# A change to a kernel

A Trainium2 kernel in raw Bass. Each change is traced through the code before it is run; then its result is given, and at the end why.

## The inputs

From the reference program:

~~~python
D_MODEL = 1024
BATCH = 1
SEQ = 512
DEPTH = 1
GLA_HEADS = 4
GLA_DK = 128
GLA_DV = 256
GLA_GATE_RANK = 16
GLA_TAU = 16.0
GLA_CHUNK = 64
NSA_HEADS = 8
NSA_GROUPS = 2
NSA_REP = NSA_HEADS // NSA_GROUPS
NSA_DH = 64
NSA_CMP_LEN = 32
NSA_CMP_STRIDE = 16
NSA_SLC_LEN = 64
NSA_N_SEL = 16
NSA_WINDOW = 512
NSA_Q_BLOCK = 128
D_FF = 2816
RMS_EPS = 1e-6
NEG = -1e30
GLA_QK_W = GLA_HEADS * GLA_DK
GLA_V_W = GLA_HEADS * GLA_DV
NSA_Q_W = NSA_HEADS * NSA_DH
NSA_KV_W = NSA_GROUPS * NSA_DH
NSA_GATE_W = NSA_HEADS * 3
IN_SPLITS = (GLA_QK_W, GLA_QK_W, GLA_V_W, GLA_V_W, GLA_GATE_RANK,
             NSA_Q_W, NSA_KV_W, NSA_KV_W, NSA_KV_W, NSA_KV_W, NSA_KV_W, NSA_KV_W,
             NSA_GATE_W, D_MODEL, D_MODEL)
IN_WIDTH = 4 * GLA_QK_W // 2 + 2 * GLA_V_W + GLA_GATE_RANK + NSA_Q_W + 6 * NSA_KV_W + NSA_GATE_W + 2 * D_MODEL
GRID_W = 64
D_MIX = D_MODEL
D_CONV = D_MIX // 2
D_ATTN = D_MIX - D_CONV
HEAD_DIM = 64
N_HEADS = D_ATTN // HEAD_DIM
CONV_WIDTH = 31
def setup_inputs(seed=0):
    out = dict(first_inputs(seed))
    for name, value in second_inputs(seed + 1).items():
        if name != "x":
            out[name + "_2"] = value
    return out
def setup_inputs(seed=0):
    import zlib
    import numpy as np
    out = dict(_drawn_inputs(seed))
    spreads = {}
    factors = {'nsa_cmp_pe_k': 8.0,
     'norm1_g_2': 8.0,
     'q_norm_g_2': 8.0,
     'k_norm_g_2': 8.0,
     'rpb_2': 8.0,
     'dw_bias_2': 20.001,
     'conv_ln_g_2': 29.197,
     'conv_ln_b_2': 31.276,
     'norm2_g_2': 5.865}
    for name, (base, spread) in spreads.items():
        noise = np.random.default_rng([zlib.crc32(name.encode()), seed]).standard_normal(out[name].shape)
        drawn = base * np.exp(spread * noise) if base else spread * noise
        out[name] = jnp.asarray(drawn.astype(out[name].dtype))
    for name, factor in factors.items():
        out[name] = (out[name] * factor).astype(out[name].dtype)
    return out
~~~

## The kernel

This version passes the check below. Parts that the changes do not touch are left out, as marked.

~~~python
from contextlib import ExitStack
import numpy as np
import concourse.bass as bass
from concourse import mybir
ALU = mybir.AluOpType
ACT = mybir.ActivationFunctionType
F32 = mybir.dt.float32
F32R = mybir.dt.float32r
I32 = mybir.dt.int32
AX = mybir.AxisListType
P = 128
S = 512
TT = S // P
D = 1024
KD = D // P
FF = 2816
KF = FF // P
# ... lines 18 to 27 left out
GW, GR, NAC = 64, 8, 16
# ... lines 29 to 41 left out
CB = 8
CW = CB * P
FIRST, ROW = 16512, 512
NBANK = 4
class Phase:
    def __init__(self, name, nt, k, c0, t0, b0):
        self.name, self.nt, self.k, self.c0, self.t0, self.b0 = name, nt, k, c0, t0, b0
# ... lines 49 to 55 left out
    def chunk_of(self, tile, k):
        if self.k == CB // 2:
            return tile // 2, (tile % 2) * self.k + k
        return tile * (self.nc4 // 4) + k // CB, k % CB
# ... lines 60 to 68 left out
PH, NCHUNK, NTILE, NBLOCK = plan()
# ... lines 70 to 124 left out
def grid_bias(rpb):
    out = np.full((QC, GR, 3, NH, KC, GR), NEG, np.float32)
    for pat, i in enumerate((0, 1, 3)):
        for c in range(QC):
            col = QC * i + c
            first = min(max(col - NAC // 2, 0), GW - NAC)
            k0, b0 = first - KEY_BASE[i], first - col + NAC - 1
# ... lines 132 to 134 left out
def two_blocks_kernel(nc, A):
    with ExitStack() as ctx:
# ... lines 137 to 139 left out
        def sem(name):
            if name not in sems:
                sems[name] = ctx.enter_context(nc.semaphore(name))
            return sems[name]
# ... lines 144 to 148 left out
        xT = sb("xT", [P, KD, S])
        raw = sb("raw", [P, 2, CW])
        wH = sb("wH", [P, 2, CW], F32R)
        wL = sb("wL", [P, 2, CW], F32R)
# ... lines 153 to 207 left out
        with ExitStack() as ffn:
            fH = sb("fH", [P, KF, S], F32R, ffn)
            fL = sb("fL", [P, KF, S], F32R, ffn)
# ... lines 211 to 234 left out
        B = [ctx.enter_context(nc.psum_tensor(f"bank{i}", [P, S], F32)) for i in range(8)]
# ... lines 236 to 258 left out
        R_UNITS = (5, 3, 5, 3)
# ... lines 260 to 269 left out
        def in1_bank(t):
            return {4: 6, 5: 7, 6: 5, 7: 4}.get(t, t % NBANK)
        def gu1_bank(t):
            return {4: 6, 5: 7, 6: 5, 7: 4}.get(t, (PH["gu1"].t0 + t) % NBANK)
        block = ctx.enter_context(nc.Block())
        @block.sync
        def _(sp):
            def load(c_slot, c_wait, block0):
                if c_wait is not None:
                    sp.wait_ge(sem("w_lo"), c_wait)
                sp.dma_start(raw[:, c_slot, :], A["w"][:, bass.ds(block0 * P, CW)])\
                    .then_inc(sem(f"w_landed{c_slot}"), 16)
            def grid_bias(n):
                sp.dma_start(bmk[:, n // 2, (n % 2) * 4:(n % 2) * 4 + 4, :], A["bias"][:, n // 2, (n % 2) * 4:(n % 2) * 4 + 4, :])\
                    .then_inc(sem("bias_landed"), 16)
            for p in PH.values():
                n4 = p.nt // 4
                if p.c0 == 0:
                    def x_tile(kt):
                        sp.dma_start(xT[:, kt, :], A["x"][kt * P:(kt + 1) * P, :]).then_inc(sem(f"x_landed{kt}"), 16)
                    x_tile(0)
                    sp.dma_start(raw[:, 0, 0:HALF], A["w"][:, 0:HALF]).then_inc(sem("first_landed"), 16)
                    x_tile(1)
                    sp.dma_start(raw[:, 0, HALF:CW], A["w"][:, HALF:CW]).then_inc(sem("w_landed0"), 16)
                    load(1, None, p.starts4[1])
                    for kt in range(2, KD):
                        x_tile(kt)
                    sp.dma_start(ct[:, 0:2 * P], A["ct"][:, 0:2 * P]).then_inc(sem("ones_landed"), 16)
                    for j in range(2, 4):
                        load(j % 2, j - 1, p.starts4[j])
                if p.name == "in2":
                    for j in range(p.nt):
                        load((p.c0 + j) % 2, p.c0 + j - 1, p.b0 + j * CB)
                        if j == 3:
                            sp.wait_ge(sem("ffn1_done"), 1)
                            grid_bias(0)
                        if 3 <= j < 8:
                            grid_bias(j - 2)
                    continue
                with sp.Fori(1 if p.c0 == 0 else 0, n4) as it:
                    for j in range(p.nc4):
                        load((p.c0 + j) % 2, it * p.nc4 + (p.c0 + j - 1), it * p.blocks4 + (p.b0 + p.starts4[j]))
# ... lines 312 to 321 stand in the diff
                pool.wait_ge(sem("w_hi"), n)
                pool.tensor_tensor(wL[:, c_slot, :], raw[:, c_slot, :], wH[:, c_slot, :].bitcast(F32),
                                   ALU.subtract).then_inc(sem("w_lo"), 1)
            def lows(c0, c1):
                with pool.Fori(0, (c1 - c0) // 2) as it:
                    for j in range(2):
                        low((c0 + j) % 2, it * 2 + (c0 + j + 1))
                if (c1 - c0) % 2:
                    low((c1 - 1) % 2, c1)
            i2 = PH["in2"].c0
            m = PH["mgn"].c0 + 2
            pool.wait_ge(sem("first_hi"), 1)
            pool.tensor_tensor(wL[:, 0, 0:HALF], raw[:, 0, 0:HALF], wH[:, 0, 0:HALF].bitcast(F32), ALU.subtract)\
                .then_inc(sem("first_lo"), 1)
            pool.wait_ge(sem("w_hi"), 1)
            pool.tensor_tensor(wL[:, 0, HALF:CW], raw[:, 0, HALF:CW], wH[:, 0, HALF:CW].bitcast(F32), ALU.subtract)\
                .then_inc(sem("w_lo"), 1)
# ... lines 339 to 346 left out
            def head_root(h):
# ... lines 348 to 351 left out
                linked(pool.tensor_scalar(t, t, -0.25, 0.75, ALU.mult, ALU.add))
# ... lines 353 to 373 left out
            def add_taps(t, n):
                for u in range(t, t + n):
                    pool.wait_ge(sem("conv_mul"), u + 1)
                    pool.wait_ge(sem("conv_add"), u + 1)
                    pool.tensor_tensor(yT[:, 3, :], yT[:, 3, :], tmp[:, u % 2, :], ALU.add)\
# ... lines 379 to 383 left out
            lows(PH["out2"].c0 + 2, NCHUNK)
        @block.scalar
        def _(act):
            act.dma_start(pv[:], A["pv"]).then_inc(sem("pv_landed"), 16)
            act.preload_act_table_set("natural_log_exp_and_others")
            def high(c_slot, landed, used):
                act.wait_ge(sem(f"w_landed{c_slot}"), landed)
                if used is not None:
                    act.wait_ge(sem("chunk_done"), used)
                act.activation(wH[:, c_slot, :], raw[:, c_slot, :], ACT.Copy).then_inc(sem("w_hi"), 1)
            def ahead(p, j, it=0, last=False):
                if last and p.c0 + p.nc4 * (p.nt // 4 - 1) + j + 2 >= NCHUNK:
                    act.wait_ge(sem("chunk_done"), it * p.nc4 + (p.c0 + j + 1))
# ... lines 397 to 400 left out
                act.wait_ge(sem("chunk_done"), it * p.nc4 + (p.c0 + j + 1))
                act.activation(wH[:, s, :], raw[:, s, :], ACT.Copy).then_inc(sem("w_hi"), 1)
            def ahead_beside(p, j, it, per):
                s = (p.c0 + j) % 2
                act.wait_ge(sem(f"w_landed{s}"), it * (per * 8) + 16 * ((p.c0 + j) // 2 + 2))
                act.wait_ge(sem("chunk_done"), it * per + (p.c0 + j + 1))
                act.activation(wH[:, s, :], raw[:, s, :], ACT.Copy).then_inc(sem("w_hi"), 1)
            def gemm(p, evict=None, mid=None, sums=None):
                def body(it, tiles, base, last=False, mid=None):
                    q = 0
                    for t in range(tiles):
                        while q < p.last_chunk(t):
                            if sums is not None and q == p.last_chunk(t) - 1:
                                act.wait_ge(sem("chunk_done"), it * p.nc4 + (p.c0 + q + 1))
                                square(sums * KD + t, lambda: B[(p.t0 + t) % NBANK][:], it)
                            ahead(p, base * p.nc4 // 4 + q, it, last)
                            q += 1
                        if mid is not None and t < 2:
                            mid[t]()
                        if evict is not None:
                            evict(it, base + t)
                n4 = p.nt // 4
                if mid is not None:
                    body(0, 4, 0, mid=mid)
                    with act.Fori(1, n4) as it:
                        body(it, 4, 0)
                elif p.name == PHASES[-1][0]:
                    with act.Fori(0, n4 - 1) as it:
                        body(it, 4, 0)
                    body(n4 - 1, 4, 0, True)
                else:
                    with act.Fori(0, n4) as it:
                        body(it, 4, 0)
                if p.nt % 4:
                    body(0, p.nt % 4, n4 * 4)
            def square(n, src, it=0, wait=None):
                if wait is not None:
# ... lines 438 to 441 left out
            def rsqrt(n, bank, width, summed, r=nr[:], guess=None):
# ... lines 443 to 445 left out
                act.activation(r if guess is None else guess, r, ACT.Exp, scale=-0.5).then_inc(sem("nr_ready"), 1)
            def high_of_x(use, gain, ready=None, norm=None, beside=False, kts=range(KD)):
                for kt in kts:
                    if ready is not None:
                        act.wait_ge(sem(ready), kt + 1)
                    act.activation(aH[:, kt, :], xT[:, kt, :], ACT.Copy, scale=vec(gain, kt))\
                        .then_inc(sem(use + "_hi"), 1)
                    if beside:
                        square(norm * KD + kt, lambda: xT[:, kt, :])
                for kt in range(KD if norm is not None and not beside else 0):
                    square(norm * KD + kt, lambda: xT[:, kt, :])
            def load_constants(part):
                a, b = ((2 * P + (NCT - 2 * P) * (part + u) // 3) for u in range(2))
                act.dma_start(ct[:, a:b], A["ct"][:, a:b]).then_inc(sem("ct_landed"), 16)
            def load_compression():
                act.dma_start(wa2[:], A["wa2"]).then_inc(sem("small_landed"), 16)
                for name, dst in (("w2k", w2k), ("w2v", w2v)):
                    act.dma_start(dst[:], A[name]).then_inc(sem("small_landed"), 16)
            def high_of_first(kt):
                act.wait_ge(sem(f"x_landed{kt}"), 16)
                act.activation(aH[:, kt, :], xT[:, kt, :], ACT.Copy, scale=vec("g_mix_pre", kt)).then_inc(sem("h1_hi"), 1)
            def squares_of_x(a, b):
                for n in range(a, b):
                    if n >= 2:
                        act.wait_ge(sem("sq_used"), n - 1)
                    act.activation(B[6 + n % 2][:], xT[:, n, :], ACT.Square).then_inc(sem("sq_ready"), 1)
            act.wait_ge(sem("first_landed"), 16)
            act.activation(wH[:, 0, 0:HALF], raw[:, 0, 0:HALF], ACT.Copy).then_inc(sem("first_hi"), 1)
# ... lines 474 to 476 left out
            act.activation(wH[:, 0, HALF:CW], raw[:, 0, HALF:CW], ACT.Copy).then_inc(sem("w_hi"), 1)
# ... lines 478 to 485 left out
            def group(p, base, tiles=4):
                for q in range(tiles * p.nc4 // 4):
                    ahead(p, base * p.nc4 // 4 + q)
# ... lines 489 to 495 left out
            rsqrt(1, B[4][:], D, (sem("sum_ready"), 1))
# ... lines 497 to 500 left out
            for j in range(4):
# ... lines 502 to 504 left out
                if j == 2:
                    act.dma_start(w1k[:], A["w1k"].rearrange("p (l o) -> p l o", o=DH)).then_inc(sem("small_landed"), 16)
                if j == 3:
                    act.dma_start(w1v[:], A["w1v"].rearrange("p (l o) -> p l o", o=DH)).then_inc(sem("small_landed"), 16)
# ... lines 509 to 537 left out
            act.wait_ge(sem("bank_free"), NBANK + PH["r"].t0)
# ... lines 539 to 570 left out
            def tanh_of_r(n):
                act.wait_ge(sem("bank_free"), NBANK + PH["mgn"].t0)
# ... lines 573 to 615 left out
            for kt in range(KD):
                if kt == OG_ROOM:
                    act.wait_ge(sem("chunk_done"), PH["mgn"].c0 + 2 * KD)
# ... lines 619 to 621 left out
            def gate(dst, tiles):
                act.wait_ge(sem("bank_free"), NBANK + PH["mgn"].t0 + tiles)
# ... lines 624 to 630 left out
            def high_mix(it, t):
                act.wait_ge(sem("pn_mix"), it * 4 + (t + 1))
                act.activation(aH[:, bass.ds(it * 4 + t, 1), :], B[(PH["pn"].t0 + t) % NBANK][:].unsqueeze(1), ACT.Copy)\
                    .then_inc(sem("mix1_hi"), 1)
            gemm(PH["pn"], high_mix)
            act.preload_act_table_set("natural_log_exp_and_others")
            gemm(PH["out1"], sums=1)
            rsqrt(2, narrow(B[4]), D, (sem("sum_ready"), 2), root, narrow(B[5]))
# ... lines 639 to 643 left out
            for kt in range(KD):
                square(2 * KD + kt, lambda: xT[:, kt, :])
                if kt == 1:
                    ahead(PH["gu1"], 2)
            def swiglu(p, tag, norm, by_k=False):
# ... lines 649 to 651 left out
                def high_f(it, j):
                    act.wait_ge(sem(tag + "_f"), it * 2 + (j + 1))
                    act.activation(fH[:, bass.ds(it * 2 + j, 1), :], tmp[:, j, :].unsqueeze(1), ACT.Copy)\
# ... lines 655 to 687 left out
            swiglu(PH["gu1"], "ff1", (3, B[5][:], D, (sem("sum_ready"), 3), nr[:], B[4][:]), True)
            act.preload_act_table_set("natural_log_exp_and_others")
            gemm(PH["dn1"], sums=3)
            rsqrt(4, narrow(B[4]), D, (sem("sum_ready"), 4), root, narrow(B[5]))
# ... lines 692 to 694 left out
            def evicted(t):
                act.wait_ge(sem("bank_free"), NBANK + p.t0 + t + 1)
# ... lines 697 to 749 left out
            rsqrt(5, B[6][:], D, (sem("sum_ready"), 5), nr[:], B[5][:])
# ... lines 751 to 831 left out
            def square_and_high(t):
                square(n5 + 4 + t, lambda: xT[:, t, :], wait=(sem("bank_free"), NBANK + q.t0 + t + 1))
                if t == 4:
                    act.wait_ge(sem("out2_conv"), 1)
                act.activation(aH[:, (t + 4) % KD, :], xT[:, t, :], ACT.Copy, scale=vec("g_norm2", t)).then_inc(sem("h4_hi"), 1)
            for t in range(2):
                square_and_high(t)
            ahead(q, 4)
            for t in range(2, 4):
                square_and_high(t)
            ahead(q, 5)
            ahead(q, 6)
            for t in range(4, KD - 1):
                square_and_high(t)
            ahead(q, 7)
            square_and_high(KD - 1)
            swiglu(PH["gu2"], "ff2", (7, B[4][:], D, (sem("sum_ready"), 8), nr[:], B[5][:]))
# ... lines 849 to 862 stand in the diff
                        if b == 0:
                            pe.wait_ge(sem("w_lo"), it * p.nc4 + (p.c0 + q + 1))
                        if first is not None and t == 0:
                            name, base_ = first if isinstance(first, tuple) else (first, 0)
                            pe.wait_ge(sem(name), base_ + k + 1)
                        block_ = slice(b * P, (b + 1) * P) if order is None else slice(order[k] * P, (order[k] + 1) * P)
                        hi, lo = wH[:, s, block_], wL[:, s, block_]
                        ka = (k + turn) % p.k if order is None else order[k]
                        pe.matmul(bank[:], hi, H[:, ka, :], start=(k == 0), stop=False)
                        pe.matmul(bank[:], hi, L[:, ka, :], start=False, stop=False)
                        mm = pe.matmul(bank[:], lo, H[:, ka, :], start=False, stop=(k == p.k - 1))
                        if b == CB - 1 or k == p.k - 1 and p.k != CB // 2:
                            mm.then_inc(sem("chunk_done"), 1)
                        if after is not None and t == 0:
                            after(k)
            def gemm(p, H=aH, L=aL, first=None, mid=None, turn=0):
                n4 = p.nt // 4
                if first is not None:
                    tile_products(p, 0, 0, 4, H, L, first, mid, turn)
                with pe.Fori(0 if first is None else 1, n4) as it:
                    tile_products(p, it, 0, 4, H, L, turn=turn)
                if p.nt % 4:
                    tile_products(p, 0, n4 * 4, p.nt % 4, H, L)
            def beside(p, it, per, banks, units, ago):
                for u in units:
# ... lines 888 to 890 left out
                    if k == 0:
                        pe.wait_ge(sem("bank_free"), it * per + (NBANK + p.t0 + t - ago))
                        pe.wait_ge(sem("w_lo"), it * per + (p.c0 + t + 1))
                    hi, lo = wH[:, s, k * P:(k + 1) * P], wL[:, s, k * P:(k + 1) * P]
# ... lines 895 to 897 left out
                    if k == KD - 1:
                        mm.then_inc(sem("chunk_done"), 1)
                return mm
            def token_sums(out, src, start, stop):
                for t in range(TT):
                    mm = pe.matmul(out[:, t:t + 1], src[:, t * P:(t + 1) * P], ones[:, 0:1], start=start and t == 0, stop=stop,
                                   skip_group_check=True)
# ... lines 905 to 910 left out
            def idle_products(n):
                for _ in range(n):
                    pe.matmul(B[7][:], ones, ct[:, 0:S], start=True, stop=True, skip_group_check=True)
# ... lines 914 to 922 left out
            for _ in range(2):
                mm = pe.matmul(B[7][:], tmp[:, 0, 0:P], tmp[:, 0, :], start=True, stop=True, skip_group_check=True)
            mm.then_inc(sem("zeros_done"), 1)
            p = PH["in1"]
            def group(g, tiles=4, **kw):
                tile_products(p, 0, 4 * g, tiles, aH, aL, **kw)
            pe.wait_ge(sem("bank_free"), NBANK)
            for k in range(KD):
                s = k // 2 % 2
                blocks_ = [slice((k % 2 * 4 + t) * P, (k % 2 * 4 + t + 1) * P) for t in range(4)]
# ... lines 933 to 937 left out
                for t in range(4):
                    pe.matmul(B[t][:], wH[:, s, blocks_[t]], aH[:, k, :], start=(k == 0), stop=False)
                if k == 0:
                    pe.wait_ge(sem("first_lo"), 1)
                else:
                    pe.wait_ge(sem("w_lo"), k // 2 + 1)
                for t in range(4):
                    pe.matmul(B[t][:], wL[:, s, blocks_[t]], aH[:, k, :], start=False, stop=False)
                pe.wait_ge(sem("h1_lo"), k + 1)
                for t in range(4):
                    mm = pe.matmul(B[t][:], wH[:, s, blocks_[t]], aL[:, k, :], start=False, stop=(k == KD - 1))
                if k % 2:
                    mm.then_inc(sem("chunk_done"), 1)
# ... lines 951 to 953 left out
            for t in range(4, 8):
                if t == 7:
                    pe.wait_ge(sem("bank_free"), NBANK + 1)
                tile_products(p, 0, t, 1, aH, aL, alone=B[in1_bank(t)], idle=True)
            group(2)
            pe.wait_ge(sem("ct_landed"), 48)
            pe.wait_ge(sem("bank_free"), NBANK + p.t0 + 8)
# ... lines 961 to 967 left out
            for i, w1 in enumerate((w1k, w1v)):
                for l in range(CL):
                    for g in range(NG):
                        r = slice(g * DH, (g + 1) * DH)
# ... lines 972 to 984 left out
            for g in range(NG):
                r = slice(g * DH, (g + 1) * DH)
# ... lines 987 to 994 left out
            pe.wait_ge(sem("bank_free"), NBANK + PH["r"].t0)
            pe.wait_ge(sem("b_ready"), GH)
            pe.wait_ge(sem("attn_zero"), 1)
            with pe.Fori(0, GH) as h:
                at = [0]
                def gate_products():
                    n = R_UNITS[at[0]]
                    first = sum(R_UNITS[:at[0]])
                    beside(PH["r"], h, 2, (3,), range(first, first + n), 0)
# ... lines 1004 to 1016 left out
                for t in range(TT):
                    c = slice(t * P, (t + 1) * P)
# ... lines 1019 to 1023 left out
                for c in range(NCH - 1):
                    r = slice((c % 2) * CH, (c % 2) * CH + CH)
# ... lines 1026 to 1030 left out
                for e in range(2):
                    ec = slice(e * P, (e + 1) * P)
                    for t in range(TT):
                        pe.matmul(B[e][:, t * P:(t + 1) * P], vS[:, t, ec], attnT[:, t, :], start=True, stop=(t == 0),
                                  skip_group_check=True)
                        for c in (2 * t, 2 * t + 1):
                            if c:
                                cc = slice(c * CH, (c + 1) * CH)
                                mm = pe.matmul(B[e][:, cc], st[:, c - 1, ec], qe[:, cc], start=False, stop=True,
                                               skip_group_check=True)
# ... lines 1041 to 1047 left out
            rows = [slice(g * DH, (g + 1) * DH) for g in range(NG)]
# ... lines 1049 to 1089 left out
            def values(r, j):
                out = B[OBANK[r % 2]]
                pe.wait_ge(sem("nsa_pTS"), r * T_OF_R + 1 + j * NG)
                if j == 0:
                    if r >= 2:
                        pe.wait_ge(sem("nsa_out"), r - 1)
                    pe.matmul(out[:], vcS[:], pT[0:NG * NCP, 0, :], start=True, stop=False,
                              skip_group_check=True).then_inc(sem("nsa_pv"), 1)
# ... lines 1098 to 1104 left out
            pe.wait_ge(sem("bank_free"), NBANK + PH["mgn"].t0)
# ... lines 1106 to 1130 left out
            for k in range(KD):
                s = (p.c0 + k // 2) % 2
                if k % 2 == 0:
                    pe.wait_ge(sem("w_lo"), p.c0 + k // 2 + 1)
                blocks_ = [slice((k % 2 * 4 + t) * P, (k % 2 * 4 + t + 1) * P) for t in range(4)]
                pe.wait_ge(sem("h2_hi"), k + 1)
                for t in range(4):
                    if k == 0:
                        pe.wait_ge(sem("bank_free"), p.t0 + t + 1)
# ... lines 1140 to 1142 left out
                for t in range(4):
                    mm = pe.matmul(B[gu1_bank(t)][:], wH[:, s, blocks_[t]], aL[:, k, :], start=False, stop=(k == KD - 1))
                if k % 2:
                    mm.then_inc(sem("chunk_done"), 1)
            for t in range(4, 8):
                if t == 6:
                    pe.wait_ge(sem("bank_free"), NBANK + p.t0 + 1)
                tile_products(p, 0, t, 1, aH, aL, alone=B[gu1_bank(t)], idle=True,
                              after=(lambda k: total(3 * KD, B[5]) if k == 6 else None) if t == 4 else None)
            with pe.Fori(2, p.nt // 4) as it:
                tile_products(p, it, 0, 4, aH, aL)
            gemm(PH["dn1"], fH, fL, first=("ff1_fL", 2))
# ... lines 1155 to 1159 left out
            def add_up(k):
                pe.wait_ge(sem("sq_ready"), 4 * KD + k + 1)
                pe.matmul(B[6][:], ones, sq[:, k % 2, :], start=(k == 0), stop=(k == KD - 1),
                          skip_group_check=True).then_inc(sem("sq_used" if k < KD - 1 else "sum_ready"), 1)
            def block_product(bank, s, b, H, L, start, stop):
                hi, lo = wH[:, s, b * P:(b + 1) * P], wL[:, s, b * P:(b + 1) * P]
                pe.matmul(bank[:], hi, H, start=start, stop=False, skip_group_check=True)
                pe.matmul(bank[:], hi, L, start=False, stop=False, skip_group_check=True)
                return pe.matmul(bank[:], lo, H, start=False, stop=stop, skip_group_check=True)
            def head_sums(pp):
# ... lines 1170 to 1172 left out
                for of in range(2):
                    for t in range(TT):
                        c = 2 * (of * TT + t)
                        mm = pe.matmul(B[6][:, c:c + 2], sq[:, of, t * P:(t + 1) * P], cst("sel")[:, 0:2], start=True, stop=True,
                                       skip_group_check=True)
# ... lines 1178 to 1190 left out
            def value_turns(pp, half):
                bank = B[6 if pp < 3 else 4]
                if half == 0:
                    pe.wait_ge(sem("bank_free"), NBANK + PH["in2"].t0 + IN2.index(("v", pp)) + 1)
# ... lines 1195 to 1205 left out
            heads = [slice(hf * DH, (hf + 1) * DH) for hf in range(2)]
            def scores(s, between=None):
# ... lines 1208 to 1211 left out
                for hf in range(2):
                    out = B[2][:, hf * GR * KC:(hf + 1) * GR * KC] if between else B[2 + hf][:, 0:GR * KC]
                    pe.matmul(out, pk[heads[hf], slot_of("q", pp), i * P:(i + 1) * P],
                              pk[heads[hf], slot_of("k", pp), KEY_BASE[i] * GR:(KEY_BASE[i] + KC) * GR],
                              start=True, stop=True, skip_group_check=True).then_inc(sem("na_s"), 1)
# ... lines 1217 to 1231 left out
            def values(s):
# ... lines 1233 to 1237 left out
                for v in range(2):
                    for hf in range(2):
                        n = 2 * hf + v
                        mm = pe.matmul(B[5][heads[hf], i * P:(i + 1) * P], VS[:, pp % 2, i, v, heads[hf]],
                                       pT2[:, s % 3, n * P:(n + 1) * P], start=(v == 0), stop=(v == 1), skip_group_check=True)
                mm.then_inc(sem("na_pv"), 1)
            bank0, bank1 = (B[(p.t0 + t) % NBANK] for t in range(2))
            s0, s1 = (p.c0 % 2, (p.c0 + 1) % 2)
            pe.wait_ge(sem("w_lo"), p.c0 + 1)
            pe.wait_ge(sem("bank_free"), p.t0 + 1)
            for k in range(KD):
                b = slice(k * P, (k + 1) * P)
                pe.wait_ge(sem("h3_hi"), k + 1)
                pe.matmul(bank0[:], wH[:, s0, b], aH[:, k, :], start=(k == 0), stop=False, skip_group_check=True)
                pe.matmul(bank0[:], wL[:, s0, b], aH[:, k, :], start=False, stop=False, skip_group_check=True)
                add_up(k)
            def low_products(ks):
                for k in ks:
                    pe.wait_ge(sem("h3_lo"), k + 1)
                    mm = pe.matmul(bank0[:], wH[:, s0, k * P:(k + 1) * P], aL[:, k, :], start=False, stop=(k == KD - 1), skip_group_check=True)
                return mm
            def high_products(k):
                b = slice(k * P, (k + 1) * P)
                pe.matmul(bank1[:], wH[:, s1, b], aH[:, k, :], start=(k == 0), stop=False, skip_group_check=True)
                pe.matmul(bank1[:], wL[:, s1, b], aH[:, k, :], start=False, stop=False, skip_group_check=True)
            pe.wait_ge(sem("w_lo"), p.c0 + 2)
            pe.wait_ge(sem("bank_free"), p.t0 + 2)
# ... lines 1265 to 1267 left out
            low_products(range(KD - 3, KD)).then_inc(sem("chunk_done"), 1)
            for k in range(KD):
                if k >= 2:
                    high_products(k)
                mm = pe.matmul(bank1[:], wH[:, s1, k * P:(k + 1) * P], aL[:, k, :], start=False, stop=(k == KD - 1), skip_group_check=True)
            mm.then_inc(sem("chunk_done"), 1)
            for t in range(2, NT2):
                if t >= 4:
                    pe.wait_ge(sem("bank_free"), NBANK + p.t0 + max(t - 1, 1))
                pe.wait_ge(sem("w_lo"), p.c0 + t + 1)
                for k in range(KD):
# ... lines 1279 to 1299 left out
                    mm = block_product(B[(p.t0 + t) % NBANK if t < 4 else t % 2], (p.c0 + t) % 2, k, aH[:, k, :], aL[:, k, :], k == 0, k == KD - 1)
                mm.then_inc(sem("chunk_done"), 1)
            p = PH["out2"]
            seen = set()
            for n, (t, k) in enumerate(OUT2):
# ... lines 1305 to 1322 left out
                if n % CB == 0:
                    pe.wait_ge(sem("w_lo"), p.c0 + n // CB + 1)
                if t not in seen:
                    if t == 0:
                        pe.wait_ge(sem("bank_free"), NBANK + p.t0 - 1)
# ... lines 1328 to 1332 left out
                    if t == 3:
                        pe.wait_ge(sem("bank_free"), NBANK + p.t0)
# ... lines 1335 to 1345 left out
                    pe.wait_ge(sem("na_lo"), k - 3)
                H, L = (aH[:, k, :], aL[:, k, :]) if k < 4 else (mH[:, k - 4, :], mL[:, k - 4, :])
                def product():
                    return block_product(B[OUT2_BANK[t]], (p.c0 + n // CB) % 2, n % CB, H, L, t not in seen, OUT2[n + 1:].count((t, k)) == 0 and
                                         all(o[0] != t for o in OUT2[n + 1:]))
                if b == 0 and slot in STEP_AT:
                    last = []
                    scores(STEP_AT[slot], lambda: last.append(product()))
                    mm = last[0]
                else:
                    mm = product()
                seen.add(t)
                if n % CB == CB - 1:
                    mm.then_inc(sem("chunk_done"), 1)
                elif n in OUT2_ALONE:
                    mm.then_inc(sem("out2_tile"), 1)
# ... lines 1362 to 1368 stand in the diff
            def link(ins):
                chain[0] += 1
                ins.then_inc(sem("dve_link"), 1)
                dve.wait_ge(sem("dve_link"), chain[0])
            dve.memset(tmp[:, 0, :], 0.0).then_inc(sem("zeros"), 1)
            dve.memset(nr[:, 0:1], 0.0).then_inc(sem("bank_free"), NBANK)
            for name, n in (("gla_head", 1), ("conv_add", 2), ("ff1_fL", 2), ("ff2_fL", 2)):
                dve.sem_inc(sem(name), n)
            def newton(n, guess=nr):
                r, x, t = nr[:], nx[:], nt_[:]
                dve.wait_ge(sem("nr_ready"), n)
                link(dve.tensor_tensor(t, guess[:], x, ALU.mult))
                link(dve.scalar_tensor_tensor(t, t, -0.5, guess[:], ALU.mult, ALU.mult))
                link(dve.scalar_tensor_tensor(r, t, 1.5, guess[:], ALU.add, ALU.mult))
            def clear_sum(n):
                if n:
                    dve.wait_ge(sem("sum_ready"), n)
                link(dve.memset(ssum[:], 0.0))
            def add_square(n, it=0):
                dve.wait_ge(sem("sq_ready"), it * 4 + (n + 1))
                dve.wait_ge(sem("sq_used"), it * 4 + n)
                dve.tensor_tensor(ssum[:], ssum[:], sq[:, n % 2, :], ALU.add).then_inc(sem("sq_used"), 1)
            def norm(n, bank, guess=nr):
                dve.wait_ge(sem("ln_ready"), n)
                link(dve.tensor_scalar(nx[:], bank[:], 1.0 / D, EPS, ALU.mult, ALU.add))
                newton(n, guess)
            def token_root(n, bank, width, guess=root):
                dve.wait_ge(sem("ln_ready"), n)
                link(dve.tensor_scalar(root_x, narrow(bank), 1.0 / width, EPS, ALU.mult, ALU.add))
# ... lines 1398 to 1400 left out
                dve.scalar_tensor_tensor(root, root_t, 1.5, guess, ALU.add, ALU.mult).then_inc(sem("root_ready"), 1)
            def low_of_x(use, gain, kt):
                dve.wait_ge(sem(use + "_hi"), kt + 1)
                dve.scalar_tensor_tensor(aL[:, kt, :], xT[:, kt, :], vec(gain, kt), aH[:, kt, :].bitcast(F32),
# ... lines 1405 to 1410 left out
            def evict(p, write, first=0, last=None):
                with dve.Fori(first, p.nt // 4 if last is None else last) as it:
                    for t in range(4):
                        dve.wait_ge(sem("chunk_done"), it * p.nc4 + (p.c0 + p.last_chunk(t)))
                        write(it, t, B[(p.t0 + t) % NBANK])
# ... lines 1416 to 1418 left out
                        .then_inc(sem("bank_free"), 1)
                return write
            def copy_and_square(p, dst, u):
# ... lines 1422 to 1424 left out
                        .then_inc(sem("bank_free"), 1)
                    add_square(u * KD + t, it)
                evict(p, write, 0, 1)
                for t in range(4, KD):
                    dve.wait_ge(sem("sq_ready"), u * KD + t + 1)
                    dve.tensor_copy(dst[:, t, :], B[(p.t0 + t) % NBANK][:]).then_inc(sem("bank_free"), 1)
# ... lines 1431 to 1433 left out
            def low_of_first(kt):
                dve.wait_ge(sem("h1_hi"), kt + 1)
                dve.scalar_tensor_tensor(aL[:, kt, :], xT[:, kt, :], vec("g_mix_pre", kt), aH[:, kt, :].bitcast(F32),
                                         ALU.mult, ALU.subtract).then_inc(sem("h1_lo"), 1)
            def add_first_squares(a, b):
                for n in range(a, b):
                    dve.wait_ge(sem("sq_ready"), n + 1)
                    dve.wait_ge(sem("sq_used"), n)
                    if n:
                        dve.tensor_tensor(ssum[:], ssum[:], B[6 + n % 2][:], ALU.add).then_inc(sem("sq_used"), 1)
# ... lines 1444 to 1456 left out
            def group(g, tiles=4):
                for t in range(4 * g, 4 * g + tiles):
                    dve.wait_ge(sem("chunk_done"), p.c0 + t + 1)
                    slot = t + IN1_FIRST if t < IN1_EARLY else t - IN1_EARLY
                    dve.tensor_tensor(pj[:, slot, :], B[(p.t0 + t) % NBANK][:], nr[:], ALU.mult)\
                        .then_inc(sem("bank_free"), 1)
            for t in range(8):
                dve.wait_ge(sem("chunk_done"), max(t + 1, 4))
                dve.tensor_tensor(pj[:, IN1_FIRST + t, :], B[in1_bank(t)][:], nr[:], ALU.mult).then_inc(sem("bank_free"), 1)
            dve.wait_ge(sem("bank_free"), NBANK + p.t0 + 8)
            for i, (tile, pe_name) in enumerate(((KCT, "pe_k"), (VCT, "pe_v"))):
                for a in range(CL // CST):
# ... lines 1469 to 1471 left out
                    dve.tensor_tensor(kin[i][:, a * CST:(a + 1) * CST, :], src, pos, ALU.add).then_inc(sem("kin_ready"), 1)
# ... lines 1473 to 1478 left out
            def log_gate(h):
                dve.wait_ge(sem("la_act"), 3 * h + 3)
                link(dve.tensor_scalar(bT[:, h, :], B[ALPHA_BANK[h]][:], vec("b_alpha", h), 0.0, ALU.add, ALU.min))
                link(dve.tensor_tensor(bT[:, h, :], bT[:, h, :], tmp[:, h % 2, :], ALU.subtract))
                dve.tensor_tensor_scan(bT[:, h, :], cst("reset"), bT[:, h, :], 0.0, ALU.mult, ALU.add)\
# ... lines 1484 to 1499 left out
            dve.wait_ge(sem("bank_free"), NBANK + PH["r"].t0)
            dve.wait_ge(sem("b_ready"), GH)
            dve.wait_ge(sem("attn_zero"), 1)
            def beside(p, it, per, t, bank, first):
                dve.wait_ge(sem("chunk_done"), it * per + (p.c0 + t + 1))
                dve.tensor_tensor(pj[:, bass.ds(it * per + (first + t), 1), :], bank[:].unsqueeze(1), nr[:].unsqueeze(1), ALU.mult)\
                    .then_inc(sem("bank_free"), 1)
            def gate_tile(h, t):
                beside(PH["r"], h, 2, t, B[3], GRR)
            with dve.Fori(0, GH) as h:
# ... lines 1510 to 1524 left out
                for c in range(NCH - 1):
# ... lines 1526 to 1529 left out
                    else:
                        dve.wait_ge(sem("gla_st"), h * (NCH - 1) + c)
                        dve.scalar_tensor_tensor(st[:, c, :], st[:, c - 1, :], dec[:, c:c + 1], u, ALU.mult, ALU.add)\
# ... lines 1533 to 1539 left out
                dve.tensor_scalar(bT[:, bass.ds(h, 1), :], B[4][:], 1.0 / DV, EPS, ALU.mult, ALU.add)\
# ... lines 1541 to 1546 left out
            def compressed(r):
                for g in range(NG):
# ... lines 1549 to 1551 left out
                    dve.tensor_tensor(scS[:, :, g, :], B[SBANK[g]][:, 0:TT * NCP].rearrange("p (i n) -> p i n", n=NCP),
                                      biasc[:, :, g, :], ALU.add).then_inc(sem("nsa_max"), 1)
# ... lines 1554 to 1558 left out
            def compressed_over_sums(r):
                dve.wait_ge(sem("cmp_exp"), r + 1)
                dve.tensor_reduce(csum[:], scS[:], AX.X, ALU.add).then_inc(sem("cmp_dve"), 1)
# ... lines 1562 to 1569 left out
            def masked_max(r, j):
# ... lines 1571 to 1574 left out
                for g in range(NG):
                    dve.wait_ge(sem("nsa_s"), (r * PER_R + j) * NG + g + 1)
                    dve.tensor_tensor_reduce(out=pS[:, k % 2, g, 0:n], in0=B[SBANK[g]][:, 0:n], in1=biasg[g][:, S - n:S],
                                             scale=-2.0 ** -r, scalar=3e38, op0=ALU.add, op1=ALU.min,
# ... lines 1579 to 1628 left out
                dve.tensor_tensor(s_, bank[:], s_, ALU.mult).then_inc(sem("bank_free"), 1)
# ... lines 1630 to 1638 left out
            def add_gated(t):
                p = PH["pn"]
                dve.wait_ge(sem("chunk_done"), p.c0 + t // 4 * p.nc4 + p.last_chunk(t % 4))
                dve.tensor_tensor(mix_bank(t), mix_bank(t), sgn[:, t, :], ALU.mult).then_inc(sem("pn_mul"), 1)
                dve.wait_ge(sem("pn_mul"), t + 1)
                dve.tensor_tensor(mix_bank(t), mix_bank(t), sg[:, t, :], ALU.add).then_inc(sem("pn_mix"), 1)
            def low_of_mix(t):
                dve.wait_ge(sem("mix1_hi"), t + 1)
                dve.tensor_tensor(aL[:, t, :], mix_bank(t), aH[:, t, :].bitcast(F32), ALU.subtract).then_inc(sem("bank_free"), 1)
# ... lines 1648 to 1654 left out
            def residual_and_low(src, gain, name, use, next_gain, spread, lows_last=False):
                dve.wait_ge(sem("root_spread"), spread)
                for kt in range(KD):
# ... lines 1658 to 1660 left out
                    dve.tensor_tensor(xT[:, kt, :], xT[:, kt, :], tmp[:, kt % 2, :], ALU.add).then_inc(sem(name), 1)
# ... lines 1662 to 1671 left out
            def swiglu_pair(p, tag, it, j, gate_bank, up_bank, gate_done, up_done):
                dve.wait_ge(sem("chunk_done"), it * 4 + (p.c0 + gate_done))
                dve.wait_ge(sem(tag + "_fL"), it * 2 + (j + 1))
                dve.tensor_tensor(sq[:, j, :], gate_bank[:], nr[:], ALU.mult).then_inc(sem("bank_free"), 1)
                dve.wait_ge(sem("bank_free"), it * 4 + (NBANK + p.t0 + 2 * j + 1))
                dve.sem_inc(sem(tag + "_gate"), 1)
                dve.wait_ge(sem("chunk_done"), it * 4 + (p.c0 + up_done))
                dve.tensor_tensor(tmp[:, j, :], up_bank[:], nr[:], ALU.mult).then_inc(sem("bank_free"), 1)
                dve.wait_ge(sem("bank_free"), it * 4 + (NBANK + p.t0 + 2 * j + 2))
# ... lines 1681 to 1698 left out
            token_root(4, B[4], D, narrow(B[5]))
# ... lines 1700 to 1706 left out
            def out_of_psum(t):
                dve.wait_ge(sem("chunk_done"), p.c0 + t + 1)
                bank = B[(p.t0 + t) % NBANK if t < 4 else t % 2][:]
# ... lines 1710 to 1712 left out
                    dve.tensor_tensor(dst, bank, nr[:], ALU.mult).then_inc(sem("bank_free"), 1)
# ... lines 1714 to 1720 left out
                                  nrc[:].rearrange("p (c r) -> p c r", r=GR), ALU.mult).then_inc(sem("bank_free"), 1)
# ... lines 1722 to 1726 left out
            def taps(n):
                for _ in range(n):
# ... lines 1729 to 1731 left out
                    if u == 0:
# ... lines 1733 to 1735 left out
                        dve.tensor_scalar(B[7][:], up[:, c, 0:S], pv[:, w:w + 1], vec("dw_bias", c), ALU.mult, ALU.add)\
                            .then_inc(sem("conv_step"), 1)
                    else:
                        dve.wait_ge(sem("conv_step"), steps[0])
                        dve.scalar_tensor_tensor(B[7][:], up[:, c, u:u + S], pv[:, w + u:w + u + 1], B[7][:],
                                                 ALU.mult, ALU.add).then_inc(sem("conv_step"), 1)
                    steps[0] += 1
            def masked_max(s):
# ... lines 1744 to 1748 left out
                for hf in range(2):
# ... lines 1750 to 1752 left out
                    dve.tensor_tensor_reduce(out=p2[:, s % 3, hf, :], in0=src, in1=bmk[:, (0, 1, 1, 2)[i], 2 * pp + hf, :],
                                             scale=-1.0, scalar=3e38, op0=ALU.add, op1=ALU.min, accum_out=nm2[:, s, hf:hf + 1])\
# ... lines 1755 to 1763 left out
            def head_roots(pp):
                r, x, t = hroot, hroot_x, hroot_t
                dve.wait_ge(sem("qk_ln"), pp + 1)
                link(dve.tensor_scalar(x, B[6][:, 0:4 * TT], 1.0 / DH, EPS, ALU.mult, ALU.add))
# ... lines 1768 to 1770 left out
                dve.scalar_tensor_tensor(r, t, 1.5, r, ALU.add, ALU.mult).then_inc(sem("qk_root"), 1)
# ... lines 1772 to 1780 left out
            for t in range(1, NT2):
# ... lines 1782 to 1803 left out
                if t == 15:
                    dve.wait_ge(sem("conv_out"), 2)
                    dve.wait_ge(sem("sum_ready"), 4)
                    dve.tensor_tensor(ssum[:], yT[:, 0, :], yT[:, 1, :], ALU.add).then_inc(sem("ln_add"), 1)
# ... lines 1808 to 1810 left out
                if t == NT2 - 2:
                    dve.wait_ge(sem("conv_step"), 3 * TAPS)
                    dve.wait_ge(sem("ln_add"), 1)
                    dve.tensor_tensor(ssum[:], B[7][:], ssum[:], ALU.add).then_inc(sem("ln_add"), 1)
                    dve.wait_ge(sem("ln_add"), 2)
                    dve.wait_ge(sem("conv_add"), TAPS + 1)
                    dve.tensor_tensor(ssum[:], ssum[:], yT[:, 3, :], ALU.add).then_inc(sem("ln_add"), 1)
# ... lines 1818 to 1822 left out
            for j in range(4):
                dve.scalar_tensor_tensor(yT[:, j, :], B[7][:], -1.0 / S, yT[:, j, :], ALU.mult, ALU.add)\
# ... lines 1825 to 1827 left out
            dve.tensor_tensor(ssum[:], sq[:, 0, :], sq[:, 1, :], ALU.add).then_inc(sem("sq_used"), 2)
# ... lines 1829 to 1838 left out
            def scaled(j):
# ... lines 1840 to 1842 left out
                dve.tensor_scalar(yT[:, j, :], yT[:, j, :], vec("ln_b", j), None, ALU.add).then_inc(sem("conv_x"), 1)
            def silu_of_conv(j):
                dve.wait_ge(sem("conv_tanh"), j + 1)
                dve.scalar_tensor_tensor(yT[:, j, :], sq[:, j % 2, :], 1.0, yT[:, j, :], ALU.add, ALU.mult)\
# ... lines 1847 to 1884 left out
            alone = list(OUT2_ALONE.values())
            def add_attended(t):
                if t in alone:
                    dve.wait_ge(sem("out2_tile"), alone.index(t) + 1)
                else:
                    dve.wait_ge(sem("chunk_done"), p.c0 + {3: 5, 5: 6, 6: 7, 7: 8}[t])
                dve.tensor_tensor(xT[:, t, :], B[OUT2_BANK[t]][:], xT[:, t, :], ALU.add).then_inc(sem("bank_free"), 1)
            def low_of_out(t):
                dve.wait_ge(sem("h4_hi"), t + 1)
                a = (t + 4) % KD
                dve.scalar_tensor_tensor(aL[:, a, :], xT[:, t, :], vec("g_norm2", t), aH[:, a, :].bitcast(F32),
                                         ALU.mult, ALU.subtract).then_inc(sem("h4_lo"), 1)
            for t in range(4):
                add_attended(t)
            for t in range(4):
                add_square(5 * KD + 4 + t)
                low_of_out(t)
            for t in range(4, KD - 1):
                add_attended(t)
            for t in range(4, KD - 1):
                add_square(5 * KD + 4 + t)
                low_of_out(t)
            add_attended(KD - 1)
            low_of_out(KD - 1)
            add_square(5 * KD + 4 + KD - 1)
# ... lines 1910 to 1918 stand in the diff
    def blocks(w):
        k, n = w.shape[0] // P, w.shape[1] // P
        return w.reshape(k, P, n, P).transpose(1, 2, 0, 3).reshape(P, -1)
    w = f["w_in"]
    z = np.zeros((D, P), np.float32)
    gw = 3 * NH
    at = np.cumsum([0, GH * DK, GH * DK, GH * DV, GH * DV, RANK, NH * DH] + 6 * [NG * DH] + [gw, D, D])
    sec = [w[:, at[i]:at[i + 1]] for i in range(len(at) - 1)]
    misc = np.concatenate([sec[4], z[:, :GATE_ROW - RANK], sec[12], z[:, :P - GATE_ROW - gw]], 1)
    nq = sec[5].reshape(D, NG, NR, DH).transpose(0, 2, 1, 3).reshape(D, NH * DH)
    k_c, v_c, k_s, v_s, k_w, v_w = sec[6:12]
    in1 = np.concatenate([sec[2], sec[0], sec[1], misc, k_c, v_c, v_s, v_w, k_s, k_w, nq], 1)
    in1 = np.concatenate([in1[:, IN1_FIRST * P:], in1[:, :IN1_FIRST * P], sec[3]], 1)
    pn = f["w_proj_nsa"].reshape(NG, NR, DH, D).transpose(1, 0, 2, 3).reshape(NH * DH, D)
    def pairs(g, u):
        return np.stack([g.reshape(D, KF, P), u.reshape(D, KF, P)], 2).reshape(D, 2 * FF)
# ... lines 1935 to 1938 left out
    def first4(a):
        return np.concatenate([a[:, :4 * D].reshape(P, 4, KD, P).transpose(0, 2, 1, 3).reshape(P, 4 * D), a[:, 4 * D:]], 1)
# ... lines 1941 to 1966 left out
def kernel(**inputs):
# ... lines 1968 to 1974 left out
    aps["out"] = nc.dram_tensor("out_x", (D, S), F32, kind="ExternalOutput").ap()
    two_blocks_kernel(nc, aps)
    r = run_bass_kernel_spmd(nc, [arrays], core_ids=[0])
    return np.asarray(r.results[0]["out_x"]).T.reshape(1, S, D)
~~~

## The check

Each version is built for the chip and then run in the instruction-level simulator with its race detector on. The run must end, and the outputs must be finite and agree with the reference within bounds. A version can fail by a data race, a semaphore race, a deadlock, NaN or inf, wrong values, a read of memory that it has not written, or a refusal by the build. The simulator fills memory that was never written with NaN and refuses most reads of bytes that still belong to an earlier tile. The race detector takes semaphore waits and drains, with what follows from them, as order. Queue order serves between TensorE's matmuls and transposes, except in the row-tile case below; on another engine it does not order a compute instruction's write after an earlier compute instruction's read, whatever the distance. It also counts as data races, when nothing orders them, two engines on one PSUM bank and 32-partition quadrant, reads included; two matmuls from different row tiles of one tiling mode into one bank and quadrant; and two Pool instructions in which different Q7 cores both read or both write the same 16 partitions, the cores being counted from each operand's start partition. A wait on an engine's compute instruction covers its earlier compute instructions. Most reads of SBUF or PSUM bytes last written under another tensor's name are refused, padding included.

## Change 1, to the kernel above

~~~diff
--- before.py
+++ after.py
@@ -312,10 +312,14 @@
                 for j in range(p.nt % 4):
                     c = n4 * 4 + j
                     load((p.c0 + c) % 2, p.c0 + c - 1, p.b0 + c * CB)
-            for kt in range(KD):
+            for kt in range(KD - 1):
                 sp.wait_ge(sem("bank_free"), NBANK + PH["dn2"].t0 + kt + 1)
                 sp.dma_start(A["out"][kt * P:(kt + 1) * P, :], xT[:, kt, :]).then_inc(sem("stored"), 16)
-            sp.wait_ge(sem("stored"), 16 * KD)
+            for h in range(2):
+                c = slice(h * S // 2, (h + 1) * S // 2)
+                sp.wait_ge(sem("half_added"), h + 1)
+                sp.dma_start(A["out"][D - P:D, c], xT[:, KD - 1, c]).then_inc(sem("stored"), 16)
+            sp.wait_ge(sem("stored"), 16 * (KD + 1))
         @block.gpsimd
         def _(pool):
             def low(c_slot, n):
@@ -849,14 +853,14 @@
             gemm(PH["dn2"])
         @block.tensor
         def _(pe):
-            def tile_products(p, it, base, tiles, H, L, first=None, mid=None, turn=0, after=None, order=None, alone=None, idle=False):
+            def tile_products(p, it, base, tiles, H, L, first=None, mid=None, turn=0, after=None, order=None, alone=None, idle=False, stop_at=None):
                 for t in range(tiles):
                     if mid is not None and t == 2:
                         mid()
                     if not idle:
                         pe.wait_ge(sem("bank_free"), it * 4 + (p.t0 + base + t + 1))
                     bank = B[(p.t0 + base + t) % NBANK] if alone is None else alone
-                    for k in range(p.k):
+                    for k in range(p.k if stop_at is None else stop_at):
                         q, b = p.chunk_of(t, k)
                         q += base * p.nc4 // 4
                         s = (p.c0 + q) % 2
@@ -1362,7 +1366,19 @@
                 elif (t, k) == (7, 3):
                     mm.then_inc(sem("out2_conv"), 1)
             gemm(PH["gu2"], first="h4_lo", mid=lambda: total(5 * KD + 4 + KD, B[4]), turn=4)
-            gemm(PH["dn2"], fH, fL, first=("ff2_fL", 2))
+            p = PH["dn2"]
+            tile_products(p, 0, 0, 4, fH, fL, first=("ff2_fL", 2))
+            for t in range(4, KD - 1):
+                tile_products(p, 0, t, 1, fH, fL)
+            t, k = KD - 1, KF - 1
+            tile_products(p, 0, t, 1, fH, fL, stop_at=k)
+            q, b = p.chunk_of(t, k)
+            bank, s, b = B[(p.t0 + t) % NBANK], (p.c0 + q) % 2, slice(b * P, (b + 1) * P)
+            for h in range(2):
+                c = slice(h * S // 2, (h + 1) * S // 2)
+                pe.matmul(bank[:, c], wH[:, s, b], fH[:, k, c], start=False, stop=False, skip_group_check=True)
+                pe.matmul(bank[:, c], wH[:, s, b], fL[:, k, c], start=False, stop=False, skip_group_check=True)
+                pe.matmul(bank[:, c], wL[:, s, b], fH[:, k, c], start=False, stop=True, skip_group_check=True).then_inc(sem("half_done"), 1)
         @block.vector
         def _(dve):
             chain = [0]
@@ -1910,9 +1926,14 @@
             norm(7, B[4], B[5])
             swiglu(PH["gu2"], "ff2")
             p = PH["dn2"]
-            for t in range(KD):
+            for t in range(KD - 1):
                 dve.wait_ge(sem("chunk_done"), p.c0 + (t // 4) * p.nc4 + p.last_chunk(t % 4))
                 dve.tensor_tensor(xT[:, t, :], B[(p.t0 + t) % NBANK][:], xT[:, t, :], ALU.add).then_inc(sem("bank_free"), 1)
+            t = KD - 1
+            for h in range(2):
+                c = slice(h * S // 2, (h + 1) * S // 2)
+                dve.wait_ge(sem("half_done"), h + 1)
+                dve.tensor_tensor(xT[:, t, c], B[(p.t0 + t) % NBANK][:, c], xT[:, t, c], ALU.add).then_inc(sem("half_added"), 1)
 def lay_out(inputs):
     f = {k: np.asarray(v) for k, v in inputs.items()}
     f = {k: (v[0] if k != "x" else v[0]) for k, v in f.items()}
~~~

### Trace

1. Hunks in order.
   - Sync queue: stores of `xT` tiles 0 to 6 wait on `bank_free`. Tile 7 goes out in two halves of 256 columns after `half_added` 1 and 2. The final wait is 16 * 9 = 144.
   - `tile_products` gains `stop_at`, which shortens the k loop.
   - Tensor queue: `gemm` for `dn2` becomes one call for tiles 0 to 3, one call each for tiles 4 to 6, tile 7 with `stop_at=21`, then six matmuls in two column halves that increment `half_done`.
   - Vector queue: tiles 0 to 6 as before. Tile 7 is added in halves after `half_done` and increments `half_added`.

2. Store counts. Seven DMAs plus two give nine, each adding 16, so 144 is reachable. `h * S // 2` gives 0:256 and 256:512. `A["out"][D - P:D, c]` covers rows 896 to 1023, which are the rows of kt = 7. `half_added` reaches 1 and then 2 from vector instructions only, so each half's store follows its own add. The vector add of columns 256:512 touches different bytes from the store of columns 0:256. The store side closes.

3. Tile indexing. The old `gemm` used `it * 4` and t = 0..3; the new calls use it = 0 and base = t. For base 5, the wait on `bank_free` is `p.t0 + 5 + 1`, the same number as 4 + (t0 + 1 + 1). The bank is B[(t0 + 5) % 4], the same as B[(t0 + 1) % 4].
   For chunks, `dn2` contracts over KF = 22 blocks. `chunk_of` for k other than 4 gives `tile * (nc4 // 4) + k // CB`, and 22 blocks need chunks 0, 1 and 2, so nc4 = 12. At base 5 the offset is 5 * 12 // 4 = 15, equal to 12 + 3. Slots and `w_lo` counts agree.

4. Tile 7. With base 7 the offset is 21, and k = 0..20 uses chunks 21, 22 and 23. The `w_lo` wait for chunk 23 is issued at k = 16, where b = 0. The tail computes `chunk_of(7, 21)` = (21 + 2, 5), so q = 23 and b = 5. This is the same slot, already waited for. `fH` and `fL` at k = 21 were waited for by tile 0 through `first=("ff2_fL", 2)`, which reaches 2 + 22 = 24. The operands are in place.

5. Are the accumulation flags right? k = 0 has start=True and clears the bank. The later matmuls have start=False and set the bits on all 512 columns. Each tail matmul covers 256 columns with start=False, so it adds to the partial sum. The three products hi·H, hi·L and lo·H are those of the old k = 21. The sum in each half is complete before its `half_done` increment. Numerically this closes.

6. Does the vector engine collide with the tensor engine on the bank? Tensor order is:
   - h = 0: three matmuls into `bank[:, 0:256]`, the last with `.then_inc(sem("half_done"), 1)`.
   - h = 1: three matmuls into `bank[:, 256:512]`, with no wait before them.

   Vector order is `dve.wait_ge(sem("half_done"), 1)`, then a read of `B[(p.t0 + 7) % NBANK][:, 0:256]`, then a wait for 2 and the second read.
   A bank is 2 KiB per partition. 512 fp32 columns are 2048 bytes, so both halves lie in one bank, in all four quadrants. The first vector read is ordered after the h = 0 matmuls. Nothing orders it against the h = 1 matmuls: the tensor queue waits on nothing from the vector engine there, and the vector engine has waited only for count 1.
   The Trainium skill's PSUM page says that a TensorE write and a VectorE read of one bank and quadrant collide even at disjoint columns, raise an error and return wrong data. The check's detector counts the same pair as a data race. In time, the h = 1 matmuls are issued straight behind the h = 0 ones, just as the vector read is released. The suspicion stands.

7. Does the second half have the same trouble? The read of columns 256:512 waits for `half_done` 2, which comes after the last matmul, so it does not have this conflict. For tiles 4 to 6 the vector read follows the tile's complete chunk count, while the tensor engine works on another of the four banks. The only pair exposed is the first half-read against the second half's matmuls.

8. Who else counted on what was removed? In `tile_products`, `chunk_done` rises at `b == CB - 1 or k == p.k - 1 and p.k != CB // 2`. For tile 7 that was k = 7, 15 and 21. `stop_at=21` drops k = 21, and the tail matmuls increment only `half_done`. The total of `chunk_done` for this phase is 23 rather than 24.
   The vector engine no longer waits for the 24th. The scalar engine runs `gemm(PH["dn2"])`, whose last body calls `ahead(p, q, 1, True)` for q = 0..11. At q = 11 the printed line `act.wait_ge(sem("chunk_done"), it * p.nc4 + (p.c0 + j + 1))` asks for c0 + 12 + 12 = c0 + 24. If the if-branch were not taken, the later printed wait asks for the same number.
   The old vector wait for tile 7 was also c0 + 12 + 12, so c0 + 24 was the earlier final count. It is now c0 + 23, and the scalar queue never finishes. Lines 397 to 400 are left out, but the wait printed before them already carries this number.

9. `bank_free` no longer receives tile 7's increment. Its printed last consumer, the store loop, ends at kt = 6 and needs NBANK + t0 + 7, which tile 6 supplies. Nothing printed waits beyond that.

10. Weighing. Two faults are found. The bank conflict of step 6 is unordered on every schedule and is met while the last matmuls run. The starved scalar wait of step 8 is also certain, but it shows only once every other queue has drained, after the conflicting accesses have executed. With the race detector active during the run, the forecast is a data race on the bank of tile 7. A hang is the close second, should the stall be reported before the race.

Verdict before the run: it fails with a data race (chance of passing: 2 in 100).

### Result

The version failed with a data race.

~~~text
PsumBankConflict: PSUM bank conflict (core 0): DVE READ(bank2) and the earlier PE WRITE(bank2) both use PSUM bank 2, partitions 0-31, and nothing orders them: the earlier instruction is PE instruction #6627 and engine DVE is only synchronized with PE instructions through #6624.
Prior Instruction I-8378 :  PE Matmult out=[dt.float32@bank2_set+256:[[512, 128], [1, 256]]] in=[dt.float32r@fH_set+11008:[[11264, 128], [1, 256]], dt.float32r@wL_set+640:[[2048, 128], [1, 128]]] start_tensor_calc=False stop_tensor_calc=True tile_size=(128, 128) tile_position=(0, 0)  update:S[half_done]++1
Current Instruction I-10396 : DVE TensorTensor wait:S[half_done]>=1 out=[dt.float32@xT_set+3584:[[4096, 128], [1, 256]]] in=[dt.float32@bank2_set:[[512, 128], [1, 256]], dt.float32@xT_set+3584:[[4096, 128], [1, 256]]] op=AluOpType.add  update:S[half_added]++1
~~~

## Trying a fix

Step 6 found this: I-8378, the third h = 0 matmul, is PE #6624; #6627 is the last h = 1 matmul. I-10396 reads bank2 after `half_done` 1. Step 8's missing `chunk_done` must return too. Separate banks per half, filled over all 22 blocks, keep the overlap; a wait would serialise it.

~~~diff
--- before.py
+++ after.py
@@ -1371,13 +1371,20 @@
             for t in range(4, KD - 1):
                 tile_products(p, 0, t, 1, fH, fL)
-            t, k = KD - 1, KF - 1
-            tile_products(p, 0, t, 1, fH, fL, stop_at=k)
-            q, b = p.chunk_of(t, k)
-            bank, s, b = B[(p.t0 + t) % NBANK], (p.c0 + q) % 2, slice(b * P, (b + 1) * P)
-            for h in range(2):
-                c = slice(h * S // 2, (h + 1) * S // 2)
-                pe.matmul(bank[:, c], wH[:, s, b], fH[:, k, c], start=False, stop=False, skip_group_check=True)
-                pe.matmul(bank[:, c], wH[:, s, b], fL[:, k, c], start=False, stop=False, skip_group_check=True)
-                pe.matmul(bank[:, c], wL[:, s, b], fH[:, k, c], start=False, stop=True, skip_group_check=True).then_inc(sem("half_done"), 1)
+            t = KD - 1
+            pe.wait_ge(sem("bank_free"), p.t0 + t + 1)
+            for k in range(KF):
+                q, b = p.chunk_of(t, k)
+                s, w = (p.c0 + q) % 2, slice(b * P, (b + 1) * P)
+                if b == 0:
+                    pe.wait_ge(sem("w_lo"), p.c0 + q + 1)
+                for h, bank in enumerate((B[(p.t0 + t) % NBANK], B[4])):
+                    c = slice(h * S // 2, (h + 1) * S // 2)
+                    pe.matmul(bank[:, c], wH[:, s, w], fH[:, k, c], start=(k == 0), stop=False, skip_group_check=True)
+                    pe.matmul(bank[:, c], wH[:, s, w], fL[:, k, c], start=False, stop=False, skip_group_check=True)
+                    mm = pe.matmul(bank[:, c], wL[:, s, w], fH[:, k, c], start=False, stop=(k == KF - 1), skip_group_check=True)
+                    if h == 0 and k == KF - 1:
+                        mm.then_inc(sem("half_done"), 1)
+                if b == CB - 1 or k == KF - 1:
+                    mm.then_inc(sem("chunk_done"), 1)
         @block.vector
         def _(dve):
@@ -1931,8 +1938,11 @@
                 dve.tensor_tensor(xT[:, t, :], B[(p.t0 + t) % NBANK][:], xT[:, t, :], ALU.add).then_inc(sem("bank_free"), 1)
             t = KD - 1
-            for h in range(2):
+            for h, bank in enumerate((B[(p.t0 + t) % NBANK], B[4])):
                 c = slice(h * S // 2, (h + 1) * S // 2)
-                dve.wait_ge(sem("half_done"), h + 1)
-                dve.tensor_tensor(xT[:, t, c], B[(p.t0 + t) % NBANK][:, c], xT[:, t, c], ALU.add).then_inc(sem("half_added"), 1)
+                if h == 0:
+                    dve.wait_ge(sem("half_done"), 1)
+                else:
+                    dve.wait_ge(sem("chunk_done"), p.c0 + (t // 4) * p.nc4 + p.last_chunk(t % 4))
+                dve.tensor_tensor(xT[:, t, c], bank[:, c], xT[:, t, c], ALU.add).then_inc(sem("half_added"), 1)
 def lay_out(inputs):
     f = {k: np.asarray(v) for k, v in inputs.items()}
~~~

The first half-add and the last three matmuls now use different banks. Tile 7 again gives three `chunk_done` increments, so the scalar wait for c0 + 24 is met. `B[4]` last served norm 7; its readers precede the vector engine's later `bank_free` increments, which the tensor engine awaits. The new risk is a left-out late use of `B[4]`, which looks unlikely because the printed `dn2` code rotates over banks 0 to 3. Chance of passing: 90 in 100.

The patched version passed the check.

The run confirms that separate banks remove the conflict and that this use of `B[4]` is safe in the check; that rested partly on left-out lines, and the patched version was not run on a chip. It cures the fault and keeps the overlap, giving up shared full-width matmuls for tile 7; `stop_at` is now unused. Correction: "I-8378, the third h = 0 matmul, is PE #6624" is false: it writes `bank2_set+256`, so it is #6627, the last h = 1 matmul. No run tested the restored `chunk_done` alone.

## Why change 1 failed

The deciding rule is that two engines may not use one PSUM bank and 32-partition quadrant unordered, whatever the columns. The check states it, and the Trainium skill's PSUM page measures it. In the original kernel the single add waited for the tile's last `chunk_done`, after every matmul.

A chip would be harmed too where the accesses overlap: the page records such a pair as a `PSUM_COLLISION`, mostly with wrong data for the reader.

The trace in hindsight. Step 6 decided it, and no run contradicts it.

Step 8's second fault is real by the printed code, but the hang itself was not run, because the race was reported first. The patched version restores the 24th increment with `if b == CB - 1 or k == KF - 1`. Its vector wait for the second half asks for that count, so the passing run shows that it is reached. The result settles step 10's open order: the race comes before any stall. Step 3's nc4 = 12 was derived from 22 blocks, with the plan lines left out.

To carry over. When an output tile is split by columns so that a reader can start early, check that the halves sit in different PSUM banks, or that the tensor engine waits for the first half's read before it writes the second half. The semaphore on the first half does not order the reader against the matmuls still writing the second. When a matmul is taken out of a shared loop, recount the increments that went with it against every engine's last wait.
